# A change to a kernel

A Trainium2 kernel in raw Bass. Each change is traced through the code before it is run; then its result is given, and at the end why.

## The inputs

From the reference program:

~~~python
D_MODEL = 1024
BATCH = 1
SEQ = 128
DEPTH = 1
DEC_BATCH = 1
DEC_SEQ = 1024
PAST_LEN = 128
F32 = jnp.float32
GRID_W = 64
EPS = 1e-6
NEG = -1e30
M_HEADS = 4
M_WIDTH = D_MODEL // 2
M_DH = M_WIDTH // M_HEADS
M_CHUNK = 64
A_HEADS = 8
A_KV = 2
A_REP = A_HEADS // A_KV
A_DH = (D_MODEL // 2) // A_HEADS
WINDOW = 128
BLOCK = 128
ROPE_BASE = 10000.0
IN_SIZES = (M_WIDTH, M_WIDTH, M_WIDTH, M_WIDTH, 4 * M_HEADS, A_HEADS * A_DH, A_KV * A_DH, A_KV * A_DH)
IN_COLS = 4 * M_WIDTH + 4 * M_HEADS + (A_HEADS + 2 * A_KV) * A_DH
N_KEYS = 128
N_EXPERTS = N_KEYS * N_KEYS
P_HEADS = 8
P_DKEY = 256
P_HALF = P_DKEY // 2
P_TOPK = 16
P_TOKBLK = 128
kernel_name = 'hybrid_mlstm_swa_peer_diffusion_step'
_drawn_inputs = setup_inputs
def setup_inputs(seed: int = 0) -> dict:
    key = jax.random.key(seed)
    ks = jax.random.split(key, 28)
    def nrm(k, shape, s=1.0):
        return (s * jax.random.normal(k, shape)).astype(F32)
    gate_base = jnp.tile(jnp.repeat(jnp.array([0.0, 3.0], F32), M_HEADS), 2)
    return {
        'x_prompt': nrm(ks[0], (BATCH, SEQ, D_MODEL)),
        'x_sample': nrm(ks[1], (DEC_BATCH, DEC_SEQ, D_MODEL)),
        'c': nrm(ks[2], (DEC_BATCH, D_MODEL)),
        'cache_attn_k': nrm(ks[3], (DEC_BATCH, DEPTH, PAST_LEN, A_KV, A_DH)),
        'cache_attn_v': nrm(ks[4], (DEC_BATCH, DEPTH, PAST_LEN, A_KV, A_DH)),
        'state_mlstm_C': nrm(ks[5], (DEC_BATCH, DEPTH, 2, M_HEADS, M_DH, M_DH)),
        'state_mlstm_n': nrm(ks[6], (DEC_BATCH, DEPTH, 2, M_HEADS, M_DH)),
        'state_mlstm_m': nrm(ks[7], (DEC_BATCH, DEPTH, 2, M_HEADS)),
        'c_ctx': nrm(ks[8], (D_MODEL,)),
        'w_ada': nrm(ks[9], (DEPTH, D_MODEL, 6 * D_MODEL), D_MODEL ** -0.5),
        'b_ada': nrm(ks[10], (DEPTH, 6 * D_MODEL), 0.01),
        'norm1_g': 1.0 + nrm(ks[11], (DEPTH, D_MODEL), 0.05),
        'norm2_g': 1.0 + nrm(ks[12], (DEPTH, D_MODEL), 0.05),
        'w_in': nrm(ks[13], (DEPTH, D_MODEL, IN_COLS), D_MODEL ** -0.5),
        'b_gates': gate_base + nrm(ks[14], (DEPTH, 4 * M_HEADS), 0.5),
        'mh_norm_g': 1.0 + nrm(ks[15], (DEPTH, M_WIDTH), 0.05),
        'q_norm_g': 1.0 + nrm(ks[16], (DEPTH, A_DH), 0.05),
        'k_norm_g': 1.0 + nrm(ks[17], (DEPTH, A_DH), 0.05),
        'sink_logits': nrm(ks[18], (DEPTH, A_HEADS)),
        'w_out': nrm(ks[19], (DEPTH, D_MODEL, D_MODEL), D_MODEL ** -0.5),
        'peer_w_q': nrm(ks[20], (DEPTH, D_MODEL, P_HEADS * P_DKEY), D_MODEL ** -0.5),
        'peer_sub_a': nrm(ks[21], (DEPTH, N_KEYS, P_HALF), P_HALF ** -0.5),
        'peer_sub_b': nrm(ks[22], (DEPTH, N_KEYS, P_HALF), P_HALF ** -0.5),
        'peer_u': nrm(ks[23], (DEPTH, N_EXPERTS, D_MODEL), D_MODEL ** -0.5),
        'peer_v': nrm(ks[24], (DEPTH, N_EXPERTS, D_MODEL), P_HEADS ** -0.5),
    }
def setup_inputs(seed=0):
    import zlib
    import numpy as np
    out = dict(_drawn_inputs(seed))
    spreads = {}
    factors = {'state_mlstm_C': 5.638,
     'state_mlstm_n': 8.0,
     'state_mlstm_m': 8.0,
     'mh_norm_g': 3.198,
     'q_norm_g': 7.988,
     'sink_logits': 44.354}
    for name, (base, spread) in spreads.items():
        noise = np.random.default_rng([zlib.crc32(name.encode()), seed]).standard_normal(out[name].shape)
        drawn = base * np.exp(spread * noise) if base else spread * noise
        out[name] = __import__('jax').numpy.asarray(drawn.astype(out[name].dtype))
    for name, factor in factors.items():
        out[name] = (out[name] * factor).astype(out[name].dtype)
    return out
~~~

## The kernel

This version passes the check below. Parts that the changes do not touch are left out, as marked.

~~~python
from contextlib import ExitStack
from itertools import chain
import numpy as np
import concourse.bass as bass
from concourse import mybir
ALU = mybir.AluOpType
ACT = mybir.ActivationFunctionType
AX = mybir.AxisListType
F32 = mybir.dt.float32
U32 = mybir.dt.uint32
P = 128
D = 1024
KD = D // P
TILES = 9
COND = 2
MH, MW = 4, 512
AH, AKV, ADH = 8, 2, 64
QKH = AH + AKV
PH, TOPK = 8, 16
# ... lines 20 to 22 left out
ADA = 6 * D
# ... lines 24 to 26 left out
EPS = 1e-6
NEG = -1e30
C1 = P + 1
NC = 2
TOKS = P // NC
# ... lines 32 to 34 left out
class Count:
    def __init__(self, eng, sem, per=0, t=0, tick=None):
        self.eng, self.sem, self.base, self.k, self.tick = eng, sem, t * per, 0, tick
    def link(self, ins):
        self.k += 1
        ins.then_inc(self.sem, 1)
        self.eng.wait_ge(self.sem, self.base + self.k)
# ... lines 42 to 201 stand in the diff
    act.activation(g.soft[:], g.lf[:, bass.ds(t * P, P)], ACT.Abs).then_inc(g.s_soft, 1)
    act.wait_ge(g.s_soft, t * 3 + 1)
    act.activation(g.soft[:], g.soft[:], ACT.Exp, scale=-1.0).then_inc(g.s_soft, 1)
    act.wait_ge(g.s_soft, t * 3 + 2)
    act.activation(g.soft[:], g.soft[:], ACT.Ln, bias=1.0).then_inc(g.s_soft, 1)
def gate_rows(dve, g, t, c, both=None):
    cols = bass.ds(t * P, P)
# ... lines 209 to 226 left out
    if both is not None:
        both.link(dve.tensor_tensor_scan(g.mx[32:64, cols][:, ::-1], g.lf[32:64, cols][:, ::-1], g.li[32:64, cols][:, ::-1],
                                         g.mprev[32:64, 0:1], ALU.add, ALU.max))
        both.link(dve.tensor_tensor(g.cum[32:64, cols], g.cum[32:64, cols], g.mx[32:64, cols], ALU.subtract))
        dve.tensor_scalar(g.inter[32:64, cols], g.cum[32:64, cols], g.mprev[32:64, 0:1], None, ALU.add)
        dve.tensor_scalar(g.rows[1][64:64 + MH, cols], g.mx[32:32 + MH, cols], -1.0, None, ALU.mult)
        dve.tensor_scalar(g.rows[1][96:96 + MH, cols], g.rows[1][0:MH, cols], g.cum[32:32 + MH, 0:1], None, ALU.add)
        dve.tensor_scalar(g.rows[1][32:32 + MH, cols], g.cum[32:32 + MH, cols], g.mprev[32:32 + MH, 0:1], None, ALU.add)
# ... lines 235 to 240 stand in the diff
        def sem(name):
# ... lines 242 to 254 stand in the diff
        kv = sb("in_kv", [P, 3 * MW])
        q = sb("in_q", [P, MW])
        qkT = sb("in_qkT", [P, 2 * MW])
        aqT = sb("in_aqT", [P, 512])
        xTp = [psum("in_xT0"), psum("in_xT1")]
        zp = [psum(f"in_z{i}") for i in range(3)]
        qkTp = psum("in_qkTp")
# ... lines 262 to 268 stand in the diff
        s_hT0 = sem("in_hT_dve")
        s_hT1 = sem("in_hT_act")
        s_z = sem("in_z_done")
        s_zd = sem("in_z_out_dve")
        s_za = sem("in_z_out_act")
        s_mid = sem("in_dve_chain")
        s_rt_in = sem("in_meansq_done")
        s_rt = sem("in_sqrt_done")
# ... lines 277 to 281 left out
        s_attT = sem("in_attT_done")
        s_attTd = g.s_attTd
# ... lines 284 to 286 left out
        s_aqTe = sem("in_aqT_out")
# ... lines 288 to 294 stand in the diff
                sp.dma_start(g10[:], io.head_norm).then_inc(s_small, 16)
                sp.dma_start(bg[:], io.b_gates).then_inc(s_small, 16)
                def load_x(t):
# ... lines 298 to 310 stand in the diff
                    c = 1 if d == 0 else TILES - 1
                    sp.dma_start(g.mprev[32 * d:32 * d + MH, c:c + 1], io.m0[:, d:d + 1],
# ... lines 313 to 332 stand in the diff
                    src = heads[:, 0:QKH * ADH].rearrange("p (h s c) -> p h s c", s=2, c=ADH // 4)
                    dst = turned[:].rearrange("p (h s c) -> p h s c", s=2, c=ADH // 4)
# ... lines 335 to 346 stand in the diff
                def turn_x(t):
                    pe.wait_ge(s_xn, t + 1)
                    for k in range(KD):
                        mm = pe.transpose(xTp[k // 4][:, (k % 4) * P:(k % 4 + 1) * P], xn[:, k * P:(k + 1) * P], g.ident[:])
# ... lines 351 to 357 left out
                def tile(t, par, first=False, last=False):
                    pe.wait_ge(s_hT0, t + 1)
                    pe.wait_ge(s_hT1, t + 1)
                    for b, (c0, n) in enumerate(((C_A, 512), (C_R, REST), (C_Q, 512), (C_K, 512), (C_V, 512), (C_O, 512))):
                        if b >= 3 or not first:
                            if b < 2:
                                pe.wait_ge(s_za, t * 4 - 2 + b)
                            elif b == 2:
                                pe.wait_ge(s_za, t * 4)
                            elif b < 5:
                                pe.wait_ge(s_zd, t * 2 + (b - 2))
                            else:
                                pe.wait_ge(s_za, t * 4 + 1)
                        for k in range(KD):
# ... lines 372 to 378 stand in the diff
                                pe.wait_ge(s_qkTe, t * 2)
                            turn_head(t, 0)
                    pe.wait_ge(s_qkTe, t * 2 + 1)
                    turn_head(t, 1)
                    pe.wait_ge(s_att, t + 1)
                    if not first:
                        pe.wait_ge(s_aqTe, t)
                        pe.wait_ge(s_attTd, t)
                    for h in range(AH // 2):
# ... lines 388 to 400 stand in the diff
                    act.wait_ge(s_xT, t + 1)
                    for k in range(4, KD):
                        last = act.activation(hT[par][:, k, :], xTp[1][:, (k - 4) * P:(k - 3) * P], ACT.Identity,
                                              bias=g.shift[:, 0, k, cnd:cnd + 1], scale=g.scale[:, 0, k, cnd:cnd + 1])
                    last.then_inc(s_hT1, 1)
                def turned_head(t, i):
# ... lines 407 to 423 stand in the diff
                        act.wait_ge(s_aqT_out, t * 16)
                    act.wait_ge(s_z, t * 6 + 5)
                    act.activation(kv[:, MW:2 * MW], zp[1][:], ACT.Copy).then_inc(s_za, 1)
                    turned_head(t, 0)
                    act.wait_ge(s_z, t * 6 + 6)
                    act.activation(kv[:, 2 * MW:3 * MW], zp[2][:], ACT.Sigmoid).then_inc(s_za, 1)
                    turned_head(t, 1)
                    act.wait_ge(s_za, t * 4 + 4)
                    act.dma_start(g.kv_dram[t], kv[:]).then_inc(s_kv_out, 16)
                    act.wait_ge(s_qkTe, t * 2 + 2)
                    act.dma_start(g.qkT_dram[t], qkT[:]).then_inc(s_qkT_out, 16)
                    act.wait_ge(s_attT, t + 1)
# ... lines 436 to 448 stand in the diff
            @block.vector
            def _(dve):
                dve.wait_ge(s_small, 33)
# ... lines 452 to 457 left out
                for d in range(2):
                    last = dve.tensor_copy(g.sel[32 * d:32 * d + MH], g.ident[32 * d:32 * d + MH, 32 * d:32 * d + MH].unsqueeze(2)
# ... lines 460 to 462 left out
                def scaled(t, par, cnd):
                    dve.wait_ge(s_xT, t + 1)
                    for k in range(4):
                        last = dve.tensor_scalar(hT[par][:, k, :], xTp[0][:, k * P:(k + 1) * P], g.scale[:, 0, k, cnd:cnd + 1],
                                                 g.shift[:, 0, k, cnd:cnd + 1], ALU.mult, ALU.add)
                    last.then_inc(s_hT0, 1)
                def tile(t, par, first=False, seed=False, last=False):
# ... lines 470 to 475 left out
                    dve.tensor_copy(heads[:, 0:NQ].rearrange("p (r g d) -> p g r d", g=AKV, d=ADH),
                                    zp[0][:].rearrange("p (g r d) -> p g r d", g=AKV, d=ADH)).then_inc(s_zd, 1)
                    dve.wait_ge(s_z, t * 6 + 2)
                    dve.tensor_copy(heads[:, NQ:NQ + REST], zp[1][:, 0:REST]).then_inc(s_zd, 1)
# ... lines 480 to 493 stand in the diff
                        dve.wait_ge(g.s_new_kv, 1)
                    dve.wait_ge(s_swap, t + 1)
                    dve.wait_ge(s_trig, t * 16 + 16)
                    cos = trig[:, 0:ADH].unsqueeze(1).to_broadcast([P, QKH, ADH])
# ... lines 498 to 500 left out
                    c.link(dve.tensor_tensor(tv, tv, sin, ALU.mult))
                    dve.tensor_tensor(heads[:, 0:NK], heads[:, 0:NK], turned[:], ALU.add).then_inc(s_rope, 1)
                    dve.wait_ge(s_rope, t + 1)
                    dve.tensor_copy(g.av[:, t + 1, :], heads[:, NK:NK + AKV * ADH])
# ... lines 505 to 510 stand in the diff
                        gate_rows(dve, g, t - 1, Count(dve, s_gmid, GATE_LINKS, t - 1),
                                  Count(dve, s_pad, 7, 1) if seed else None)
                    dve.wait_ge(s_attT, t + 1)
# ... lines 514 to 526 stand in the diff
    PAIRS = SLOTS // NC
# ... lines 528 to 537 left out
    HALF = NSIDE // 2 * P
# ... lines 539 to 585 left out
    with ExitStack() as ctx:
        def sb(name, shape, dt=F32, **kw):
            return ctx.enter_context(nc.sbuf_tensor(name, shape, dt, **kw))
        def sem(name):
            return ctx.enter_context(nc.semaphore(name))
        def psum(name, shape=(P, 512)):
            return ctx.enter_context(nc.psum_tensor(name, list(shape), F32))
        def ml(name, shape, dt=F32):
            return g.state.enter_context(nc.sbuf_tensor(name, shape, dt))
# ... lines 595 to 598 left out
        cols = [ml(f"ml_cols{d}", [P, 5, MH]) for d in range(2)]
# ... lines 600 to 607 left out
        gate2 = sb("fx_gate2", [P, D])
# ... lines 609 to 621 left out
        ss = sb("rt_ss", [P, 1])
# ... lines 623 to 637 left out
        with ExitStack() as early:
            def esb(name, shape, dt=F32):
                return early.enter_context(nc.sbuf_tensor(name, shape, dt, side="right"))
# ... lines 641 to 664 left out
        acc = [psum(f"fx_acc{i}") for i in range(2)]
# ... lines 666 to 671 left out
        R = [x[:].rearrange("p (h n) -> p h n", n=256) for x in (acc[1], qP[0], qP[1])]
# ... lines 673 to 695 left out
        s_small = sem("fx_small_in")
        s_const = sem("fx_const_ready")
        s_wo = sem("at_w_out_in")
        s_wom = sem("at_w_out_scaled")
        s_g1 = sem("at_gate1_in")
        s_g2 = sem("fx_gate2_in")
# ... lines 702 to 705 left out
        s_x = sem("at_x_in")
# ... lines 707 to 725 left out
        s_xr = sem("rt_x1_in")
        s_sq = sem("rt_x1_squared")
        s_ms = sem("rt_x1_meansq")
        s_rt = sem("rt_x1_sqrt")
        s_rr = sem("rt_x1_rms_ready")
        s_xn = sem("rt_xn_ready")
# ... lines 732 to 760 left out
        with nc.Block() as block:
            @block.sync
            def _(sp):
# ... lines 764 to 780 left out
                def mixer(t):
                    for k in range(SUBS):
                        if k == (3 if t == 0 else 0):
                            load_h(t)
                        if k == 2 and t:
                            sp.wait_ge(s_x1o, t * 16)
                            sp.wait_ge(s_xn, 1)
                            sp.dma_start(x1[:], io.x[t]).then_inc(s_x, 16)
                        if k == 10 and t + 1 < TILES:
                            load_head(t + 1)
                        if k == 14:
# ... lines 792 to 798 stand in the diff
                        if m >= WQ:
# ... lines 800 to 819 left out
                    sp.dma_start(io.y[t], h2r[t % 2][0][:]).then_inc(s_st, 16)
# ... lines 821 to 827 stand in the diff
# ... lines 828 to 849 left out
                def pair(t, r):
                    if t and r == 2:
# ... lines 852 to 858 stand in the diff
                        sp.wait_ge(s_qd, NSIDE * STREAMED)
                        sp.wait_ge(s_x1o, TILES * 16)
                        for half in range(2):
                            part = slice(half * HALF, (half + 1) * HALF)
# ... lines 863 to 869 left out
                sp.dma_start(cv[:], io.cache_v).then_inc(s_small, 16)
                sp.dma_start(sink[:], io.sink).then_inc(s_small, 16)
                sp.dma_start(mhg[:], io.mh_g[0:1, :].rearrange("o (k p) -> p (o k)", p=P),
                             allow_slow_non_contiguous=True).then_inc(s_small, 16)
# ... lines 874 to 880 stand in the diff
# ... lines 881 to 886 left out
            def _(pool):
                c = Count(pool, s_pool)
                def mixer(t):
                    for k in range(SUBS):
# ... lines 891 to 894 left out
                        if k == 8:
                            pool.wait_ge(s_hr, t + 1)
                            pool.wait_ge(s_mo, t * 16 + 16)
                            hv = hs.rearrange("p (h n) -> p h n", h=MH)
# ... lines 899 to 1302 left out
            def _(dve):
# ... lines 1304 to 1412 left out
                def choose(t):
# ... lines 1414 to 1438 left out
                    HH = PH // 2
# ... lines 1440 to 1459 left out
                    HS = PH // NC
# ... lines 1461 to 1574 left out
def program(nc, tensors):
    ctx = ExitStack()
    io = Names()
    io.x = tensors["x"]
    io.cond_cols = tensors["cond_cols"]
    io.w_ada = tensors["w_ada"]
    io.b_ada = tensors["b_ada"]
    io.norm_cols = tensors["norm_cols"]
    io.w_in = tensors["w_in"]
    io.b_gates = tensors["b_gates"]
    io.head_norm = tensors["head_norm"]
    io.trig = tensors["trig"]
    io.m0 = tensors["m0"]
    io.c0 = tensors["c0"]
    io.cache_kT = tensors["cache_kT"]
    io.cache_v = tensors["cache_v"]
    io.att_mask = tensors["att_mask"]
    io.sink = tensors["sink"]
    io.mh_g = tensors["mh_g"]
    io.w_out = tensors["w_out"]
    io.w_q = tensors["w_q"]
    io.subT = tensors["subT"]
    io.uv = tensors["uv"]
    io.y = tensors["y"]
    io.new_kv = tensors["new_kv"]
    io.new_c = tensors["new_c"]
    io.new_m = tensors["new_m"]
    with ctx:
        def sb(name, shape, dt=F32):
            return ctx.enter_context(nc.sbuf_tensor(name, shape, dt))
        def dram(name, shape):
# ... lines 1606 to 1614 stand in the diff
        g.s_m0 = ctx.enter_context(nc.semaphore("m0_in"))
# ... lines 1616 to 1622 stand in the diff
        g.aqT_dram = dram("aqT_scratch", (TILES, P, 512))
        g.x1_dram = dram("x1_scratch", (TILES, P, D))
        with ExitStack() as mixers:
            def msb(name, shape, dt=F32):
                return mixers.enter_context(nc.sbuf_tensor(name, shape, dt))
            g.akT = msb("att_kT", [P, (TILES + 2) * P])
            g.av = msb("att_v", [P, TILES + 2, AKV * ADH])
            with ExitStack() as state:
                def ssb(name, shape, dt=F32):
                    return state.enter_context(nc.sbuf_tensor(name, shape, dt))
# ... lines 1633 to 1635 left out
                g.neg_after = ssb("neg_after", [P, MH, P])
# ... lines 1637 to 1640 left out
                g.back = ssb("gate_cum_back", [64, P])
# ... lines 1642 to 1647 stand in the diff
                    g.cum = ssb("gate_cum", [64, ROW])
# ... lines 1649 to 1653 left out
def layout(inputs):
# ... lines 1655 to 1657 left out
    def cols(a):
# ... lines 1659 to 1707 left out
OUTS = {
# ... lines 1709 to 1726 left out
    y, kv, cn, m = (r[f"result_{name}"] for name in OUTS)
    half = AKV * ADH
# ... lines 1729 to 1732 left out
~~~

## The check

Each version is built for the chip and then run in the instruction-level simulator with its race detector on. The run must end, and the outputs must be finite and agree with the reference within bounds. A version can fail by a data race, a semaphore race, a deadlock, NaN or inf, wrong values, a read of memory that it has not written, or a refusal by the build. The simulator fills memory that was never written with NaN and refuses most reads of bytes that still belong to an earlier tile. The race detector takes semaphore waits and drains, with what follows from them, as order. Queue order serves between TensorE's matmuls and transposes, except in the row-tile case below; on another engine it does not order a compute instruction's write after an earlier compute instruction's read, whatever the distance. It also counts as data races, when nothing orders them, two engines on one PSUM bank and 32-partition quadrant, reads included; two matmuls from different row tiles of one tiling mode into one bank and quadrant; and two Pool instructions in which different Q7 cores both read or both write the same 16 partitions, the cores being counted from each operand's start partition. A wait on an engine's compute instruction covers its earlier compute instructions. Most reads of SBUF or PSUM bytes last written under another tensor's name are refused, padding included.

## Change 1, to the kernel above

~~~diff
--- before.py
+++ after.py
@@ -42,160 +42,91 @@
         if self.tick is not None:
             self.eng.sem_inc(self.tick, 1)
 def conditioning(nc, g, io):
-    GROUPS = 3
-    GC = ADA // GROUPS
+    GC = 2 * D
     STRIPS = 4
     CH = GC // STRIPS
-    RING = 4
     with ExitStack() as ctx:
         def sb(name, shape, dt=F32):
             return ctx.enter_context(nc.sbuf_tensor(name, shape, dt))
         def sem(name):
             return ctx.enter_context(nc.semaphore(name))
-        wbuf = [sb(f"ada_w{j}", [P, GC]) for j in range(RING)]
-        mod = sb("ada_rows", [COND, ADA])
+        wbuf = [sb(f"ada_w{j}", [P, GC]) for j in range(KD)]
+        mod = sb("ada_rows", [COND, GC])
         cond = sb("ada_cond", [P, KD, COND])
-        silu = sb("ada_silu", [P, KD, COND])
-        norms = sb("ada_norms", [P, 2, KD])
-        sel2 = sb("ada_sel2", [COND, COND, P])
-        xt = sb("ada_x", [P, 2, D])
-        sq = sb("ada_sq", [P, D])
-        ss = sb("ada_ss", [P, TILES])
-        gate = [wbuf[i][:, 0:D] for i in range(2 * COND)]
-        acc = [ctx.enter_context(nc.psum_tensor(f"ada_acc{j}", [P, CH], F32)) for j in range(GROUPS)]
-        colT = ctx.enter_context(nc.psum_tensor("ada_colT", [P, 4, KD, COND], F32))
-        rowB = [ctx.enter_context(nc.psum_tensor(f"ada_rowB{j}", [P, CH], F32)) for j in range(4)]
+        acc = ctx.enter_context(nc.psum_tensor("ada_acc", [P, CH], F32))
+        colT = ctx.enter_context(nc.psum_tensor("ada_colT", [P, 2, KD, COND], F32))
         s_small = sem("ada_small_in")
-        s_x = [sem(f"ada_x_in{j}") for j in range(2)]
-        s_w = [sem(f"ada_w_in{j}") for j in range(RING)]
-        s_mm = sem("ada_chunk_done")
+        s_w = [sem(f"ada_w_in{j}") for j in range(KD // 2)]
         s_grp = sem("ada_group_done")
         s_mod = sem("ada_rows_ready")
         s_exp = sem("ada_exp_done")
         s_silu = sem("ada_silu_done")
-        s_sq = sem("ada_square_done")
-        s_ms = sem("ada_meansq_done")
-        s_rt = sem("ada_sqrt_done")
         s_dve = sem("ada_dve_chain")
         s_pool = sem("ada_pool_chain")
         s_const = sem("ada_const_done")
         s_col = sem("ada_cols_done")
-        s_row = sem("ada_row_done")
-        s_rowe = sem("ada_row_out")
-        s_gst = sem("ada_gates_stored")
         with nc.Block() as block:
             @block.sync
             def _(sp):
                 sp.dma_start(cond[:], io.cond_cols).then_inc(s_small, 16)
-                sp.dma_start(mod[:], io.b_ada).then_inc(s_small, 16)
-                sp.dma_start(norms[:], io.norm_cols).then_inc(s_small, 16)
-                for c in range(GROUPS * KD):
-                    grp, k = divmod(c, KD)
-                    if c >= RING:
-                        sp.wait_ge(s_mm, c - RING + 1)
-                    sp.dma_start(wbuf[c % RING][:], io.w_ada[k * P:(k + 1) * P, grp * GC:(grp + 1) * GC]
-                                 ).then_inc(s_w[c % RING], 16)
+                sp.dma_start(mod[:], io.b_ada[:, 0:GC]).then_inc(s_small, 16)
+                sp.dma_start(g.norms[:], io.norm_cols).then_inc(s_small, 16)
+                for k in range(KD):
+                    sp.dma_start(wbuf[k][:], io.w_ada[k * P:(k + 1) * P, 0:GC]).then_inc(s_w[k // 2], 16)
+                sp.dma_start(g.xn[:], io.x[0]).then_inc(g.s_x, 16)
                 for k in range(KD):
                     sp.dma_start(g.w_in[:, k, :], io.w_in[k * P:(k + 1) * P, :]).then_inc(g.s_w_in, 16)
-                for i in range(2 * COND):
-                    sp.wait_ge(s_rowe, 2 * i + 2)
-                    sp.dma_start(g.gate_dram[i], gate[i]).then_inc(s_gst, 16)
-                sp.wait_ge(s_gst, 32 * COND)
             @block.scalar
             def _(act):
-                for i in range(2):
-                    act.dma_start(xt[:, i, :], io.x[i]).then_inc(s_x[i], 16)
                 act.wait_ge(s_small, 48)
-                act.activation(silu[:], cond[:], ACT.Exp, scale=-1.0).then_inc(s_exp, 1)
-                for i in range(TILES):
-                    act.wait_ge(s_x[i % 2], 16 * (i // 2 + 1))
-                    act.activation(sq[:], xt[:, i % 2, :], ACT.Square, accum_out=ss[:, i:i + 1]).then_inc(s_sq, 1)
-                    act.wait_ge(s_sq, i + 1)
-                    if i + 2 < TILES:
-                        act.dma_start(xt[:, i % 2, :], io.x[i + 2]).then_inc(s_x[i % 2], 16)
-                act.wait_ge(s_ms, 1)
-                act.activation(g.rstd[:], g.rstd[:], ACT.Sqrt).then_inc(s_rt, 1)
+                act.activation(g.silu[:], cond[:], ACT.Exp, scale=-1.0).then_inc(s_exp, 1)
             @block.gpsimd
             def _(pool):
                 c = Count(pool, s_pool)
                 c.link(pool.memset(g.ident[:], 0.0))
-                c.link(pool.memset(sel2[:], 0.0))
                 c.link(pool.memset(g.neg_after[:], 0.0))
                 c.link(pool.memset(g.neg_before[:], 0.0))
-                c.link(pool.affine_select(out=g.ident[:], in_=g.ident[:], compare_op=ALU.not_equal, fill=1.0,
-                                          base=0, pattern=[[-1, P]], channel_multiplier=1))
-                c.link(pool.affine_select(out=sel2[:], in_=sel2[:], compare_op=ALU.not_equal, fill=1.0,
-                                          base=0, pattern=[[-1, COND], [0, P]], channel_multiplier=1))
-                c.link(pool.affine_select(out=g.neg_after[:], in_=g.neg_after[:], compare_op=ALU.is_ge, fill=NEG,
-                                          base=0, pattern=[[0, MH], [1, P]], channel_multiplier=-1))
+                pool.affine_select(out=g.ident[:], in_=g.ident[:], compare_op=ALU.not_equal, fill=1.0,
+                                   base=0, pattern=[[-1, P]], channel_multiplier=1).then_inc(s_const, 1)
+                pool.affine_select(out=g.neg_after[:], in_=g.neg_after[:], compare_op=ALU.is_ge, fill=NEG,
+                                   base=0, pattern=[[0, MH], [1, P]], channel_multiplier=-1)
                 pool.affine_select(out=g.neg_before[:], in_=g.neg_before[:], compare_op=ALU.is_ge, fill=NEG,
                                    base=0, pattern=[[0, MH], [-1, P]], channel_multiplier=1).then_inc(s_const, 1)
             @block.tensor
             def _(pe):
                 pe.wait_ge(s_silu, 1)
                 pe.wait_ge(s_small, 48)
-                for grp in range(GROUPS):
+                pe.wait_ge(s_const, 1)
+                for k in range(KD):
+                    pe.wait_ge(s_w[k // 2], 32)
+                    for s in range(STRIPS):
+                        pe.matmul(acc[32 * s:32 * s + COND, :], g.silu[:, k, :], wbuf[k][:, s * CH:(s + 1) * CH],
+                                  start=(k == 0), stop=False)
+                for s in range(STRIPS):
+                    mm = pe.matmul(acc[32 * s:32 * s + COND, :], g.ident[0:COND, 0:COND], mod[:, s * CH:(s + 1) * CH],
+                                   start=False, stop=True)
+                mm.then_inc(s_grp, 1)
+                pe.wait_ge(s_mod, STRIPS)
+                for i in range(2):
                     for k in range(KD):
-                        c = grp * KD + k
-                        pe.wait_ge(s_w[c % RING], 16 * (c // RING + 1))
-                        for s in range(STRIPS):
-                            mm = pe.matmul(acc[grp][32 * s:32 * s + COND, :], silu[:, k, :], wbuf[c % RING][:, s * CH:(s + 1) * CH],
-                                           start=(k == 0), stop=False)
-                        mm.then_inc(s_mm, 1)
-                    if grp == 0:
-                        pe.wait_ge(s_const, 1)
-                    for s in range(STRIPS):
-                        o = grp * GC + s * CH
-                        mm = pe.matmul(acc[grp][32 * s:32 * s + COND, :], g.ident[0:COND, 0:COND], mod[:, o:o + CH],
-                                       start=False, stop=True)
-                    mm.then_inc(s_grp, 1)
-                pe.wait_ge(s_mod, GROUPS * STRIPS)
-                for i, part in enumerate((0, 1, 3, 4)):
-                    for k in range(KD):
-                        mm = pe.transpose(colT[:, i, k, :], mod[:, part * D + k * P:part * D + (k + 1) * P],
-                                          g.ident[0:COND, 0:COND])
+                        mm = pe.transpose(colT[:, i, k, :], mod[:, i * D + k * P:i * D + (k + 1) * P], g.ident[0:COND, 0:COND])
                 mm.then_inc(s_col, 1)
-                n = 0
-                for part in (2, 5):
-                    for cnd in range(COND):
-                        for half in range(2):
-                            if n >= 4:
-                                pe.wait_ge(s_rowe, n - 3)
-                            o = part * D + half * 512
-                            pe.matmul(rowB[n % 4][:], sel2[:, cnd, :], mod[:, o:o + 512],
-                                      start=True, stop=True).then_inc(s_row, 1)
-                            n += 1
             @block.vector
             def _(dve):
                 c = Count(dve, s_dve)
                 dve.wait_ge(s_exp, 1)
                 dve.wait_ge(s_small, 48)
-                c.link(dve.tensor_scalar(silu[:], silu[:], 1.0, None, ALU.add))
-                c.link(dve.reciprocal(silu[:], silu[:]))
-                dve.tensor_tensor(silu[:], silu[:], cond[:], ALU.mult).then_inc(s_silu, 1)
-                dve.wait_ge(s_sq, TILES)
-                dve.tensor_scalar(g.rstd[:], ss[:], 1.0 / D, EPS, ALU.mult, ALU.add).then_inc(s_ms, 1)
-                dve.wait_ge(s_rt, 1)
-                c.link(dve.reciprocal(g.rstd[:], g.rstd[:]))
-                for grp in range(GROUPS):
-                    dve.wait_ge(s_grp, grp + 1)
-                    for s in range(STRIPS):
-                        o = grp * GC + s * CH
-                        dve.tensor_copy(mod[:, o:o + CH], acc[grp][32 * s:32 * s + COND, :]).then_inc(s_mod, 1)
+                c.link(dve.tensor_scalar(g.silu[:], g.silu[:], 1.0, None, ALU.add))
+                c.link(dve.reciprocal(g.silu[:], g.silu[:]))
+                dve.tensor_tensor(g.silu[:], g.silu[:], cond[:], ALU.mult).then_inc(s_silu, 1)
+                dve.wait_ge(s_grp, 1)
+                for s in range(STRIPS):
+                    dve.tensor_copy(mod[:, s * CH:(s + 1) * CH], acc[32 * s:32 * s + COND, :]).then_inc(s_mod, 1)
                 dve.wait_ge(s_col, 1)
-                for i in range(2):
-                    c.link(dve.tensor_copy(g.shift[:, i], colT[:, 2 * i]))
-                    c.link(dve.tensor_scalar(g.scale[:, i], colT[:, 2 * i + 1], 1.0, None, ALU.add))
-                    c.link(dve.tensor_tensor(g.scale[:, i], g.scale[:, i],
-                                             norms[:, i].unsqueeze(2).to_broadcast([P, KD, COND]), ALU.mult))
-                n = 0
-                for i in range(2):
-                    for cnd in range(COND):
-                        for half in range(2):
-                            dve.wait_ge(s_row, n + 1)
-                            dve.tensor_copy(gate[i * COND + cnd][:, half * 512:(half + 1) * 512],
-                                            rowB[n % 4][:]).then_inc(s_rowe, 1)
-                            n += 1
+                dve.tensor_copy(g.shift[:, 0], colT[:, 0])
+                c.link(dve.tensor_scalar(g.scale[:, 0], colT[:, 1], 1.0, None, ALU.add))
+                c.link(dve.tensor_tensor(g.scale[:, 0], g.scale[:, 0],
+                                         g.norms[:, 0].unsqueeze(2).to_broadcast([P, KD, COND]), ALU.mult))
 GATE_LINKS = 4
 def gate_logs(act, g, t, s_in):
     act.wait_ge(s_in, t + 1)
@@ -235,6 +166,9 @@
     dve.tensor_scalar(g.rows[0][32:32 + MH, cols], g.cum[0:MH, cols], g.mprev[0:MH, bass.ds(t, 1)], None,
                       ALU.add).then_inc(g.s_rows, 1)
 def project_in(nc, g, io):
+    AW = 3
+    PARTS = (2, 3, 4, 5)
+    EACH = KD // 2
     with ExitStack() as ctx:
         def sb(name, shape, dt=F32):
             return ctx.enter_context(nc.sbuf_tensor(name, shape, dt))
@@ -242,13 +176,18 @@
             return ctx.enter_context(nc.semaphore(name))
         def psum(name):
             return ctx.enter_context(nc.psum_tensor(name, [P, 512], F32))
-        xn = sb("in_xn", [P, D])
+        xn = g.xn
+        junk = sb("in_square", [P, D])
+        ada_w = [sb(f"in_ada_w{i}", [P, D]) for i in range(AW)]
+        ada_acc = [sb(f"in_ada_acc{i}", [P, D]) for i in range(COND)]
+        ada_b = sb("in_ada_bias", [P, D])
+        one = sb("in_one", [P, 1])
         hT = [sb(f"in_hT{i}", [P, KD, P]) for i in range(2)]
         trig = sb("in_trig", [P, 2 * ADH])
         heads = sb("in_heads", [P, QKH * ADH + AKV * ADH + 4 * MH])
         sqh = sb("in_sqh", [P, QKH * ADH])
         turned = sb("in_turned", [P, QKH * ADH])
-        rms = sb("in_rms", [P, QKH])
+        rms = sb("in_rms", [P, QKH + 1])
         g10 = sb("in_g10", [P, QKH * ADH])
         bg = sb("in_bg", [P, 4 * MH])
         gates = sb("in_gates", [P, P])
@@ -262,7 +201,16 @@
         aqTp = psum("in_aqTp")
         akTp = psum("in_akTp")
         s_small = sem("in_small_in")
-        s_x = sem("in_x_in")
+        s_x = g.s_x
+        s_xsq = sem("in_x_squared")
+        s_xr = sem("in_x_rms_ready")
+        s_aw = [sem(f"in_ada_w_in{i}") for i in range(AW)]
+        s_ab = sem("in_ada_bias_in")
+        s_a = sem("in_ada_summed")
+        s_at = sem("in_ada_turned")
+        s_ae = sem("in_ada_out")
+        s_ac = sem("in_ada_chain")
+        s_gst = sem("in_gate_row_stored")
         s_xn = sem("in_xn_ready")
         s_trig = sem("in_trig_in")
         s_xT = sem("in_xT_done")
@@ -288,7 +236,7 @@
         s_aqT_out = sem("in_aqT_stored")
         s_pad = sem("in_pads_zeroed")
         s_gmid = sem("in_gate_chain")
-        MID = 6
+        MID = 5
         with nc.Block() as block:
             @block.sync
             def _(sp):
@@ -298,13 +246,33 @@
                     sp.dma_start(xn[:], io.x[t]).then_inc(s_x, 16)
                 def load_trig(t):
                     sp.dma_start(trig[:], io.trig[t]).then_inc(s_trig, 16)
+                def ada(t):
+                    if t % 2 == 0 and t:
+                        n = t // 2 - 1
+                        if PARTS[n] in (2, 5):
+                            sp.wait_ge(s_ae, n + 1)
+                            for cnd in range(COND):
+                                sp.dma_start(g.gate_dram[n // 3 * COND + cnd:n // 3 * COND + cnd + 1, :],
+                                             junk[32 * cnd:32 * cnd + 1, :]).then_inc(s_gst, 16)
+                    if t < 2 * len(PARTS):
+                        o = PARTS[t // 2] * D
+                        if t % 2 == 0:
+                            if t:
+                                sp.wait_ge(s_a, COND * (t * EACH))
+                            else:
+                                sp.wait_ge(s_ac, 1)
+                            sp.dma_start(ada_b[0:1, :], io.b_ada[0:1, o:o + D]).then_inc(s_ab, 16)
+                        for m in range(t * EACH, (t + 1) * EACH):
+                            if m >= AW:
+                                sp.wait_ge(s_a, COND * (m - AW + 1))
+                            k = m % KD
+                            sp.dma_start(ada_w[m % AW][:], io.w_ada[k * P:(k + 1) * P, o:o + D]).then_inc(s_aw[m % AW], 16)
                 def tile(t, last=False):
                     if not last:
                         sp.wait_ge(s_xT, t + 1)
                         load_x(t + 1)
                     sp.wait_ge(s_rope, t)
                     load_trig(t)
-                load_x(0)
                 load_trig(0)
                 sp.wait_ge(s_pad, 7)
                 for d in range(2):
@@ -313,20 +281,22 @@
                                  allow_slow_non_contiguous=True).then_inc(g.s_m0, 16)
                 sp.wait_ge(s_xT, 1)
                 load_x(1)
+                ada(0)
                 sp.wait_ge(g.s_m0, 32)
                 sp.wait_ge(g.s_new_kv, 1)
                 sp.dma_start(io.new_kv, g.new_kv[:]).then_inc(g.s_m0, 16)
-                with sp.Fori(1, TILES - 1) as t:
-                    tile(t)
-                tile(TILES - 1, True)
+                for t in range(1, TILES):
+                    tile(t, t == TILES - 1)
+                    ada(t)
                 sp.wait_ge(g.s_m0, 48)
+                sp.wait_ge(s_gst, 16 * 2 * COND)
             @block.gpsimd
             def _(pool):
                 pool.memset(gates[:], 0.0).then_inc(s_small, 1)
                 def normalise(t):
                     pool.wait_ge(s_x, t * 16 + 16)
-                    pool.tensor_tensor(xn[:], xn[:], g.rstd[:, bass.ds(t, 1)].to_broadcast([P, D]),
-                                       ALU.mult).then_inc(s_xn, 1)
+                    pool.wait_ge(s_xr, t + 1)
+                    pool.tensor_tensor(xn[:], xn[:], rms[:, QKH:QKH + 1].to_broadcast([P, D]), ALU.mult).then_inc(s_xn, 1)
                 def swap(t):
                     pool.wait_ge(s_normed, t + 1)
                     pool.sem_inc(g.s_tick, 1)
@@ -335,12 +305,10 @@
                     pool.tensor_copy(dst[:, :, 0, :], src[:, :, 1, :])
                     pool.tensor_copy(dst[:, :, 1, :], src[:, :, 0, :]).then_inc(s_swap, 1)
                 normalise(0)
-                normalise(1)
-                swap(0)
-                with pool.Fori(1, TILES - 1) as t:
-                    normalise(t + 1)
+                for t in range(TILES):
                     swap(t)
-                swap(TILES - 1)
+                    if t + 1 < TILES:
+                        normalise(t + 1)
             @block.tensor
             def _(pe):
                 pe.wait_ge(g.s_w_in, 16 * KD)
@@ -372,7 +340,9 @@
                             mm = pe.matmul(zp[b % 3][:, 0:n], hT[par][:, k, :], g.w_in[:, k, c0:c0 + n],
                                            start=(k == 0), stop=(k == KD - 1))
                         mm.then_inc(s_z, 1)
-                        if b == 2 and not last:
+                        if b == 3 and not last:
+                            if t >= 2:
+                                pe.wait_ge(s_ae, t // 2)
                             turn_x(t + 1)
                         if b == 4:
                             if not first:
@@ -388,13 +358,25 @@
                         pe.transpose(aqTp[:, h * P:(h + 1) * P], heads[:, h * P:(h + 1) * P], g.ident[:])
                     pe.transpose(akTp[:, 0:P], heads[:, AH * ADH:QKH * ADH], g.ident[:])
                     pe.transpose(akTp[:, 2 * P:3 * P], gates[:], g.ident[:]).then_inc(s_attT, 1)
+                def ada_out(n):
+                    pe.wait_ge(s_a, COND * (n + 1) * KD)
+                    for cnd in range(COND):
+                        if PARTS[n] in (3, 4):
+                            for k in range(KD):
+                                mm = pe.matmul(akTp[:, 3 * P + k * COND + cnd:3 * P + k * COND + cnd + 1],
+                                               ada_acc[cnd][:, k * P:(k + 1) * P], one[:], start=True, stop=True)
+                        else:
+                            for half in range(2):
+                                mm = pe.matmul(xTp[half][32 * cnd:32 * cnd + 1, :], one[:],
+                                               ada_acc[cnd][:, half * 512:(half + 1) * 512], start=True, stop=True)
+                    mm.then_inc(s_at, 1)
                 turn_x(0)
-                tile(0, 0, first=True)
-                tile(1, 1)
-                with pe.Fori(0, (TILES - 3) // 2) as i:
-                    tile(i * 2 + 2, 0)
-                    tile(i * 2 + 3, 1)
-                tile(TILES - 1, 0, last=True)
+                for t in range(TILES):
+                    if t and t % 2 == 0:
+                        pe.wait_ge(s_hT0, t + 1)
+                        pe.wait_ge(s_hT1, t + 1)
+                        ada_out(t // 2 - 1)
+                    tile(t, t % 2, first=t == 0, last=t == TILES - 1)
             @block.scalar
             def _(act):
                 def scaled(t, par, cnd):
@@ -407,17 +389,19 @@
                     act.wait_ge(s_qkT, t * 2 + (i + 1))
                     act.activation(qkT[:, i * MW:(i + 1) * MW], qkTp[:], ACT.Copy).then_inc(s_qkTe, 1)
                 def tile(t, par, first=False, last=False):
-                    act.wait_ge(s_rt_in, t + 1)
+                    if not last:
+                        squared(t + 1)
+                    act.wait_ge(s_rt_in, t + 2)
                     act.activation(rms[:], rms[:], ACT.Sqrt).then_inc(s_rt, 1)
                     act.wait_ge(s_z, t * 6 + 3)
                     if not first:
                         act.wait_ge(s_qkT, t * 2)
                         act.wait_ge(s_kv_out, t * 16)
                     act.activation(q[:], zp[2][:], ACT.Copy, scale=float(P) ** -0.5).then_inc(s_za, 1)
+                    act.wait_ge(s_z, t * 6 + 4)
+                    act.activation(kv[:, 0:MW], zp[0][:], ACT.Copy).then_inc(s_za, 1)
                     if not last:
                         scaled(t + 1, 1 - par, 1)
-                    act.wait_ge(s_z, t * 6 + 4)
-                    act.activation(kv[:, 0:MW], zp[0][:], ACT.Copy).then_inc(s_za, 1)
                     if not first:
                         gate_logs(act, g, t - 1, s_attTd)
                         act.wait_ge(s_qkT_out, t * 16)
@@ -436,13 +420,18 @@
                     act.activation(aqT[:], aqTp[:], ACT.Copy).then_inc(s_aqTe, 1)
                     act.wait_ge(s_aqTe, t + 1)
                     act.dma_start(g.aqT_dram[t], aqT[:]).then_inc(s_aqT_out, 16)
+                def squared(t):
+                    act.wait_ge(s_x, t * 16 + 16)
+                    if t == 4:
+                        act.wait_ge(s_gst, 16 * COND)
+                    act.activation(junk[:], xn[:], ACT.Square, scale=(ADH / D) ** 0.5,
+                                   accum_out=rms[:, QKH:QKH + 1]).then_inc(s_xsq, 1)
+                squared(0)
+                act.wait_ge(s_rt_in, 1)
+                act.activation(rms[:, QKH:QKH + 1], rms[:, QKH:QKH + 1], ACT.Sqrt).then_inc(s_rt, 1)
                 scaled(0, 0, 0)
-                tile(0, 0, first=True)
-                tile(1, 1)
-                with act.Fori(0, (TILES - 3) // 2) as i:
-                    tile(i * 2 + 2, 0)
-                    tile(i * 2 + 3, 1)
-                tile(TILES - 1, 0, last=True)
+                for t in range(TILES):
+                    tile(t, t % 2, first=t == 0, last=t == TILES - 1)
                 act.wait_ge(s_kv_out, 16 * TILES)
                 act.wait_ge(s_qkT_out, 16 * TILES)
                 act.wait_ge(s_aqT_out, 16 * TILES)
@@ -480,14 +469,20 @@
                     dve.wait_ge(s_zd, t * 2 + 2)
                     c.link(dve.tensor_tensor(sqh[:], heads[:, 0:NK], heads[:, 0:NK], ALU.mult))
                     hv = heads[:, 0:NK].rearrange("p (h d) -> p h d", d=ADH)
-                    c.link(dve.tensor_reduce(rms[:], sqh[:].rearrange("p (h d) -> p h d", d=ADH), AX.X, ALU.add))
+                    c.link(dve.tensor_reduce(rms[:, 0:QKH], sqh[:].rearrange("p (h d) -> p h d", d=ADH), AX.X, ALU.add))
+                    if not last:
+                        dve.wait_ge(s_xsq, t + 2)
                     dve.tensor_scalar(rms[:], rms[:], 1.0 / ADH, EPS, ALU.mult, ALU.add).then_inc(s_rt_in, 1)
-                    dve.wait_ge(s_rt, t + 1)
-                    c.link(dve.reciprocal(rms[:], rms[:]))
-                    c.link(dve.tensor_tensor(hv, hv, rms[:].unsqueeze(2).to_broadcast([P, QKH, ADH]), ALU.mult))
+                    dve.wait_ge(s_rt, t + 2)
+                    dve.reciprocal(rms[:], rms[:]).then_inc(s_xr, 1)
+                    dve.wait_ge(s_xr, t + 2)
+                    c.link(dve.tensor_tensor(hv, hv, rms[:, 0:QKH].unsqueeze(2).to_broadcast([P, QKH, ADH]), ALU.mult))
                     dve.tensor_tensor(heads[:, 0:NK], heads[:, 0:NK], g10[:], ALU.mult).then_inc(s_normed, 1)
-                    if not last:
-                        scaled(t + 1, 1 - par, 1)
+                    adds = range(t * EACH, (t + 1) * EACH) if t < 2 * len(PARTS) else ()
+                    if t and t % 2 == 0:
+                        ada_take(t // 2 - 1)
+                    for m in adds[:1]:
+                        ada_add(m)
                     dve.wait_ge(s_normed, t + 1)
                     if first:
                         dve.tensor_copy(g.new_kv[:], heads[:, NQ:NQ + 2 * AKV * ADH]).then_inc(g.s_new_kv, 1)
@@ -505,6 +500,12 @@
                     gv = gates[:].rearrange("p (s d r) -> p s d r", s=2, d=2)[:, :, :, 0:MH]
                     dve.tensor_tensor(gv, heads[:, NK + AKV * ADH:].rearrange("p (d s r) -> p s d r", d=2, s=2),
                                       bg[:].rearrange("p (d s r) -> p s d r", d=2, s=2), ALU.add).then_inc(s_att, 1)
+                    for m in adds[1:2]:
+                        ada_add(m)
+                    if not last:
+                        scaled(t + 1, 1 - par, 1)
+                    for m in adds[2:]:
+                        ada_add(m)
                     if not first:
                         if seed:
                             dve.wait_ge(g.s_m0, 32)
@@ -514,13 +515,43 @@
                     dve.tensor_copy(g.akT[:, bass.ds(t * P + P, P)], akTp[:, 0:P])
                     dve.tensor_copy(g.li[:, bass.ds(t * P, P)], akTp[0:64, 2 * P:3 * P])
                     dve.tensor_copy(g.lf[:, bass.ds(t * P, P)], akTp[64:P, 2 * P:3 * P]).then_inc(s_attTd, 1)
+                def ada_add(m):
+                    k = m % KD
+                    if k == 0:
+                        dve.wait_ge(s_ab, 16 * (m // KD + 1))
+                        if m:
+                            dve.wait_ge(s_at, m // KD)
+                    else:
+                        dve.wait_ge(s_a, COND * m)
+                    dve.wait_ge(s_aw[m % AW], 16 * (m // AW + 1))
+                    for cnd in range(COND):
+                        dve.scalar_tensor_tensor(ada_acc[cnd][:], ada_w[m % AW][:], g.silu[:, k, cnd:cnd + 1],
+                                                 ada_b[:] if k == 0 else ada_acc[cnd][:], ALU.mult, ALU.add).then_inc(s_a, 1)
+                def ada_take(n):
+                    dve.wait_ge(s_at, n + 1)
+                    cols = akTp[:, 3 * P:3 * P + KD * COND].rearrange("p (k c) -> p k c", c=COND)
+                    if PARTS[n] == 3:
+                        dve.tensor_copy(g.shift[:, 1], cols).then_inc(s_ae, 1)
+                    elif PARTS[n] == 4:
+                        ca.link(dve.tensor_scalar(g.scale[:, 1], cols, 1.0, None, ALU.add))
+                        dve.tensor_tensor(g.scale[:, 1], g.scale[:, 1],
+                                          g.norms[:, 1].unsqueeze(2).to_broadcast([P, KD, COND]), ALU.mult).then_inc(s_ae, 1)
+                    else:
+                        for half in range(2):
+                            for cnd in range(COND):
+                                ins = dve.tensor_copy(junk[32 * cnd:32 * cnd + 1, half * 512:(half + 1) * 512],
+                                                      xTp[half][32 * cnd:32 * cnd + 1, :])
+                        ins.then_inc(s_ae, 1)
+                ca = Count(dve, s_ac)
+                dve.memset(one[:], 1.0)
+                ca.link(dve.memset(ada_b[:], 0.0))
+                dve.wait_ge(s_xsq, 1)
+                dve.tensor_scalar(rms[:, QKH:QKH + 1], rms[:, QKH:QKH + 1], 1.0 / ADH, EPS, ALU.mult, ALU.add).then_inc(s_rt_in, 1)
+                dve.wait_ge(s_rt, 1)
+                dve.reciprocal(rms[:, QKH:QKH + 1], rms[:, QKH:QKH + 1]).then_inc(s_xr, 1)
                 scaled(0, 0, 0)
-                tile(0, 0, first=True)
-                tile(1, 1, seed=True)
-                with dve.Fori(0, (TILES - 3) // 2) as i:
-                    tile(i * 2 + 2, 0)
-                    tile(i * 2 + 3, 1)
-                tile(TILES - 1, 0, last=True)
+                for t in range(TILES):
+                    tile(t, t % 2, first=t == 0, seed=t == 1, last=t == TILES - 1)
 def mix_and_experts(nc, g, io):
     GROUP = 8
     DEPTH = GROUP // NC
@@ -792,7 +823,7 @@
                             sp.wait_ge(s_x1, t * 2 + 2)
                             sp.dma_start(g.x1_dram[t], x1[:]).then_inc(s_x1o, 16)
                             if t == 0:
-                                sp.dma_start(gate1[:], g.gate_dram[1]).then_inc(s_g1, 16)
+                                sp.dma_start(gate1[:], g.gate_dram[1:1 + 1, :].to_broadcast([P, D])).then_inc(s_g1, 16)
                         yield
                 def chunk(m):
                     if m < NSIDE * STREAMED:
@@ -821,7 +852,7 @@
                 def begin():
                     for d in range(2):
                         sp.wait_ge(s_hst[d], 16 * TILES)
-                    sp.dma_start(gate2[:], g.gate_dram[COND]).then_inc(s_g2, 16)
+                    sp.dma_start(gate2[:], g.gate_dram[COND:COND + 1, :].to_broadcast([P, D])).then_inc(s_g2, 16)
                 def load_cell(u):
                     t, d = divmod(u, 2)
                     ti = tiles(t)[d]
@@ -852,7 +883,7 @@
                         load_x1(t - 1)
                     if t == 1 and r == 4:
                         sp.wait_ge(s_gated, 2)
-                        sp.dma_start(gate2[:], g.gate_dram[COND + 1]).then_inc(s_g2, 16)
+                        sp.dma_start(gate2[:], g.gate_dram[COND + 1:COND + 1 + 1, :].to_broadcast([P, D])).then_inc(s_g2, 16)
                     if t and r == 12:
                         store_y(t - 1)
                     if t == STREAMED - 1 and r == start(t):
@@ -874,7 +905,7 @@
                 sp.dma_start(subT[:], io.subT).then_inc(s_small, 16)
                 load_head(0)
                 sp.dma_start(x1[:], io.x[0]).then_inc(s_x, 16)
-                sp.dma_start(gate1[:], g.gate_dram[0]).then_inc(s_g1, 16)
+                sp.dma_start(gate1[:], g.gate_dram[0:0 + 1, :].to_broadcast([P, D])).then_inc(s_g1, 16)
                 for k in range(KD):
                     sp.dma_start(w_out[:, k, :], io.w_out[k * P:(k + 1) * P, :]).then_inc(s_wo, 16)
                 for m in range(WQ):
@@ -1606,9 +1637,11 @@
             return nc.dram_tensor(name, shape, F32, kind="Internal").ap()
         g = Names()
         g.ident = sb("ident", [P, P])
-        g.rstd = sb("rstd", [P, TILES])
+        g.norms = sb("norms", [P, 2, KD])
+        g.silu = sb("silu", [P, KD, COND])
         g.shift = sb("shift", [P, 2, KD, COND])
         g.scale = sb("scale", [P, 2, KD, COND])
+        g.s_x = ctx.enter_context(nc.semaphore("in_x_in"))
         g.s_w_in = ctx.enter_context(nc.semaphore("w_in_in"))
         g.s_tick = ctx.enter_context(nc.semaphore("tick"))
         g.s_new_kv = ctx.enter_context(nc.semaphore("new_kv_ready"))
@@ -1616,7 +1649,7 @@
         g.s_soft = ctx.enter_context(nc.semaphore("gate_softplus_ready"))
         g.s_rows = ctx.enter_context(nc.semaphore("gate_rows_ready"))
         g.s_attTd = ctx.enter_context(nc.semaphore("in_attT_out_dve"))
-        g.gate_dram = dram("gate_scratch", (2 * COND, P, D))
+        g.gate_dram = dram("gate_scratch", (2 * COND, D))
         g.kv_dram = dram("kv_scratch", (TILES, P, 3 * MW))
         g.h_dram = dram("h_scratch", (2, TILES, P, MW))
         g.qkT_dram = dram("qkT_scratch", (TILES, P, 2 * MW))
@@ -1642,6 +1675,7 @@
                 g.li = ssb("gate_in", [64, ROW])
                 with ExitStack() as weights:
                     g.w_in = weights.enter_context(nc.sbuf_tensor("w_in", [P, KD, IN_COLS], F32, side="right"))
+                    g.xn = weights.enter_context(nc.sbuf_tensor("in_xn", [P, D], F32, side="right"))
                     conditioning(nc, g, io)
                     g.new_kv = weights.enter_context(nc.sbuf_tensor("new_kv", [P, 2 * AKV * ADH], F32, side="right"))
                     g.lf = ssb("gate_forget", [64, ROW])
~~~

### Trace

**Step 1. Hunks in order.**
- `conditioning`: one group of 2048 columns, eight `wbuf`, one `acc`, smaller `colT`. The norms, silu and x[0] load go to `g.norms`, `g.silu`, `g.xn`. The rms pass and gate rows leave.
- `project_in` allocations: `junk`, `ada_w` x3, `ada_acc` x2, `ada_b`, `one`, and an eleventh column in `rms`. New semaphores are `s_xsq`, `s_xr`, `s_aw`, `s_ab`, `s_a`, `s_at`, `s_ae`, `s_ac`, `s_gst`. `MID` becomes 5.
- SP: `ada(t)` streams weights and stores gate rows; loops are unrolled.
- Pool: `normalise` waits on `s_xr`; order is swap, then normalise.
- PE: `turn_x` moves to b == 3 with a wait on `s_ae`; `ada_out` writes `xTp` or `akTp` columns from 384.
- ACT: `squared`, and `scaled` after the kv copy.
- DVE: `ada_add`, `ada_take`, 11-wide rms, `scaled` moved later.
- Mixer: gate loads broadcast from `[4, D]` DRAM.
- `program`: names, `gate_scratch` shape, `g.xn` on the right side.

**Step 2. Conditioning.** SP puts two loads on each `s_w[k // 2]`, and PE waits for 32, the full total, so partial completions of the two cannot satisfy it. The ident select increments `s_const` to 1 before the bias matmul uses it. `mod` is overwritten by DVE only after `s_grp`, and the `colT` transposes wait for `s_mod` 4. The shift copy has no increment, but the linked instruction behind it covers it. `g.norms` and `g.silu` are written here under the names used later.

**Step 3. Space.** `w_in` takes 90,624 bytes per partition, `xn` 4,096, and the printed `in_*` buffers about 63 KB. Several state tensors are in left-out lines, so the total cannot be formed, and no verdict is drawn from it.

**Step 4. The rms column.** Could ACT overwrite `rms[:, 10]` while Pool reads it? `squared(t+1)` waits `s_x` (t+2)*16. That load follows `s_xT` t+1, which follows `s_xn` t+1, Pool's increment on that very read. DVE's 11-wide scale waits `s_xsq` t+2, and Pool's `normalise(t+1)` waits `s_xr` t+2. Counts: the prologue gives `s_rt_in` 1, `s_rt` 1, `s_xr` 1; tile 0 waits for 2, tile 8 for 10. They match. In the last tile no new square exists; the extra column is merely rescaled, and `s_z` orders it behind Pool.

**Step 5. `junk`.** ACT writes it in `squared`, DVE in `ada_take(0)` during tile 2. DVE waits `s_xsq` 4 there, so `squared(3)` is over. `squared(4)` waits `s_gst` 32, which is both row stores. The last rows, n = 3, are taken in tile 8, after `squared(8)` (waited in tile 7). No gap.

**Step 6. Weight ring.** m = 0..2 load freely; m = 3 waits `s_a` 2, which DVE reaches in tile 0. At t = 1, m = 7 waits `s_a` 10, that is m = 4, the first add of DVE tile 1. That tile needs `squared(2)`, and x[2] was requested in `tile(1)` before `ada(1)`. No cycle. `ada_b` for n = 1 waits `s_a` 16, after its m = 0 reader. Each `s_aw` slot has one load in flight. m = 8 waits `s_at` 1 before rewriting `ada_acc`. At m = 31 the wait is `s_a` 58, met in tile 7.

**Step 7. `xTp` sharing, t = 2.** PE waits `s_hT0` 3 and `s_hT1` 3, so both engines have finished reading the x transposes of tile 2. `ada_out(0)` writes `xTp[0]` and `xTp[1]`, rows 0 and 32, then `s_at` 1. DVE copies and raises `s_ae` 1; `turn_x(3)` in tile 2 waits `s_ae` 1. The xTp bank traffic is ordered.

**Step 8. `akTp` sharing, t = 4.** Here n = 1 and `PARTS[1]` is 3, so the target is `akTp[:, 3 * P + k * COND + cnd ...]`, all 128 partitions. The bank is one 2 KiB tensor, and DVE reads the other columns of it at the end of its tile 3: `dve.tensor_copy(g.akT[...], akTp[:, 0:P])` and the two copies from columns 256 to 383. Do these precede `ada_out(1)`?

PE, in order: tile 3's transposes, the last one raising `s_attT` to 4; then `wait s_hT0 5`, `wait s_hT1 5`, `wait s_a 32`; then the matmuls. DVE tile 3, in order: `adds[:1]` m = 12, `adds[1:2]` m = 13, `scaled(4)` raising `s_hT0` to 5, `adds[2:]` m = 14 and 15 raising `s_a` to 32, `gate_rows`, `dve.wait_ge(s_attT, 4)`, the three reads, and `s_attTd` 4.

So every DVE increment that PE waits for is issued before DVE even waits on `s_attT`. ACT's `s_hT1` 5 comes from `scaled(4)` in its tile 3, ahead of `turned_head`; it cannot carry `s_attTd` 4 either. ACT's `gate_logs` in that tile asks only for `s_attTd` 3.

**Step 9. Is there another wait that helps?** PE's own `pe.wait_ge(s_attTd, t)` stands inside `tile`, before the attention transposes; for t = 4 it comes after `ada_out(1)`. The one in tile 3 required only 3. The `s_ae` wait of tile 3's `turn_x(4)` asks for 1, from DVE tile 2. Lines 351 to 357 lie in or next to `turn_x`, called before tile 3's final transposes, so a wait there could not cover reads gated by `s_attT` 4. The reads and matmuls are both released by the end of PE tile 3 and nothing separates them. The columns differ, but the Trainium skill's PSUM page says two engines touching one bank and quadrant collide, disjoint columns included.

**Step 10. Repeats and the rest.** At t = 6 (`PARTS[2]` = 4) the same holds: `s_a` 48 is met in DVE tile 5 before its `akTp` reads. `ada_take` itself waits `s_at`, and PE's next `akTp` write waits for `s_att` t+1, raised after the take. Matmul operands are legal: K = 128, M = 128 by N = 1, and M = 1 by N = 512 at partitions 0 and 32. Gate rows are stored, waited for with `s_gst` 64, then broadcast from DRAM; the row indices 0 to 3 match n // 3 * COND + cnd.

**Step 11. Weighing.** The counts and loops close without deadlock, and values look right. The one open place is `ada_out(1)` against DVE's tile 3 reads of `akTp`, unordered on every schedule. The forecast is a data race reported on that PSUM bank, with a small reserve for the space total that cannot be formed.

Verdict before the run: it fails with a data race (chance of passing: 6 in 100).

### Result

The version failed with a data race.

~~~text
PsumBankConflict: PSUM bank conflict (core 0): DVE READ(in_akTp) and the earlier PE WRITE(in_akTp) both use PSUM bank 7, partitions 0-31, and nothing orders them: the earlier instruction is PE instruction #354 and engine DVE is only synchronized with PE instructions through #344.
Prior Instruction I-753 :  PE Matmult out=[dt.float32@in_akTp_set+387:[[512, 128], [1, 1]]] in=[dt.float32@in_one_set:[[1, 128], [1, 1]], dt.float32@in_ada_acc1_set+128:[[1024, 128], [1, 128]]] start_tensor_calc=True stop_tensor_calc=True tile_size=(128, 128) tile_position=(0, 0) 
Current Instruction I-1869 : DVE TensorCopy wait:S[in_attT_done]>=4 out=[dt.float32@att_kT_set+512:[[1408, 128], [1, 128]]] in=[dt.float32@in_akTp_set:[[512, 128], [1, 128]]] 
~~~

## Trying a fix

Step 8 found this: PE #354 is a matmul of `ada_out(1)` into `in_akTp` column 387. DVE's unordered read, under `in_attT_done` >= 4, is tile 3's `akTp[:, 0:P]` copy. `ada_out` must wait for `s_attTd` t, which also covers Step 10's repeat at t = 6.

~~~diff
--- before.py
+++ after.py
@@ -376,4 +376,5 @@
                         pe.wait_ge(s_hT0, t + 1)
                         pe.wait_ge(s_hT1, t + 1)
+                        pe.wait_ge(s_attTd, t)
                         ada_out(t // 2 - 1)
                     tile(t, t % 2, first=t == 0, last=t == TILES - 1)
~~~

`s_attTd` reaches t on the last `akTp` read of DVE tile t - 1, so both that read and the two before it precede the matmuls. That read needs only `s_attT` t, raised by PE tile t - 1, and the ACT gate work of that tile, so no cycle appears. No buffer or count changes. The remaining risk is a second fault that this one hid in later tiles or in the left-out mixer lines. Chance of passing: 88 in 100.

The patched version passed the check.

The pass confirms that the wait orders DVE's `akTp` reads before `ada_out`'s matmuls, and the check finds no second fault; it was not run on a chip. The patch cures the fault; at t = 2, 4, 6 and 8 PE now starts tile t only after DVE's `akTp` reads of tile t - 1. At t = 2 and 8 the wait is surplus, since `ada_out` writes `xTp`; the `PARTS[n] in (3, 4)` branch would suffice. The forecast's "ACT gate work" rests on left-out lines of `gate_rows`. Its "needs only" is too narrow: DVE's queue also puts that tile's adds before the read, which `ada_out`'s own `s_a` wait already needs, and at t = 2 the wait for `g.s_m0` 32, which SP's early loads raise.

## Why change 1 failed

The deciding rule is that two engines on one PSUM bank and quadrant need an order, even at disjoint columns; the check's rules and the Trainium skill's PSUM page agree. In the earlier passing kernel no matmul went to `akTp` outside `tile`, where `pe.wait_ge(s_attTd, t)` guarded the transposes. By that page a chip would be harmed whenever the accesses overlap: error 1004 and, mostly, wrong data for the reader. Not run on a chip.

The trace in hindsight. Step 8 decided it, and step 9 ruled out the other waits.

Step 11 is false in "The one open place is `ada_out(1)`". `ada_out(2)` before tile 6 has the same gap, as step 10 itself found. The patched version guards both, through `s_attTd` 4 and 6.

Step 3 left the space total open because of left-out lines; the failing version was built and run, so it fitted. Step 9 reasoned around left-out lines near `turn_x`, but only from where they are called. The patched version's pass supports steps 4 to 7 in the simulator only.

To carry over. When a new matmul borrows spare columns of a PSUM tensor that another engine still reads, check that its waits cover that engine's last earlier read of the bank, at any column, in the quadrants that the matmul writes. Counts that the reader raises before that read do not.
